# A change to a kernel

A Trainium2 kernel in raw Bass. Each change is traced through the code before it is run; then its result is given, and at the end why.

## The inputs

From the reference program:

~~~python
D_MODEL = 1024
BATCH = 1
SEQ = 256
DEPTH = 2
DEC_BATCH = 8
DEC_SEQ = 1
PAST_LEN = 1024
PAGE_SIZE = 128
N_A_LAYERS = DEPTH // 2
N_B_LAYERS = DEPTH - N_A_LAYERS
D_PLE = 256
D_FF = 2816
EPS = 1e-6
SSM_EXPAND = 2
D_INNER = SSM_EXPAND * D_MODEL
SSM_HEAD_DIM = 64
SSM_HEADS = D_INNER // SSM_HEAD_DIM
SSM_GROUPS = 8
HEADS_PER_GROUP = SSM_HEADS // SSM_GROUPS
D_STATE = 128
CONV_W = 4
CONV_DIM = D_INNER + 2 * SSM_GROUPS * D_STATE
SSD_CHUNK = 128
ATT_HEAD_DIM = 64
ATT_HEADS = D_MODEL // ATT_HEAD_DIM
ATT_KV_HEADS = 4
ATT_GROUP = ATT_HEADS // ATT_KV_HEADS
WINDOW = 128
Q_BLOCK = 128
ROPE_THETA = 10000.0
kernel_name = "yoco_mamba2_swa_sink_macaron_decoder_step"
F32 = jnp.float32
~~~

The reference program's inputs, by name, type and shape:

~~~text
x_prompt: float32 [1, 256, 1024]
x_sample: float32 [8, 1, 1024]
state_ssm: float32 [1, 8, 32, 64, 128]
state_conv: float32 [1, 8, 3, 4096]
cache_k: float32 [8, 128, 4, 64]
cache_v: float32 [8, 128, 4, 64]
p_prompt: float32 [2, 1, 256, 256]
p_sample: float32 [2, 8, 1, 256]
ffn1_norm: float32 [2, 1024]
ffn1_wi: float32 [2, 1024, 5632]
ffn1_wo: float32 [2, 2816, 1024]
mix_norm: float32 [2, 1024]
ffn2_norm: float32 [2, 1024]
ffn2_wi: float32 [2, 1024, 5632]
ffn2_wo: float32 [2, 2816, 1024]
ple_norm: float32 [2, 1024]
ple_gate: float32 [2, 1024, 1024]
ple_proj: float32 [2, 256, 1024]
ssm_in: float32 [1, 1024, 6176]
ssm_conv_w: float32 [1, 4, 4096]
ssm_conv_b: float32 [1, 4096]
ssm_dt_bias: float32 [1, 32]
ssm_a_log: float32 [1, 32]
ssm_d: float32 [1, 32]
ssm_norm: float32 [1, 2048]
ssm_out: float32 [1, 2048, 1024]
kv_norm: float32 [1024]
w_kv: float32 [1024, 512]
k_norm: float32 [64]
w_q: float32 [1, 1024, 1024]
q_norm: float32 [1, 64]
attn_sinks: float32 [1, 16]
w_o: float32 [1, 1024, 1024]
~~~

## The kernel

This version passes the check below. Parts that the changes do not touch are left out, as marked.

~~~python
from contextlib import ExitStack
import numpy as np
import concourse.bass as bass
from concourse import mybir
F32 = mybir.dt.float32
F32R = mybir.dt.float32r
ACT = mybir.ActivationFunctionType
ALU = mybir.AluOpType
AX = mybir.AxisListType
P = 128
D = 1024
KT = D // P
T = 256
SEQS = 8
N = T + SEQS
FT = 2816 // P
EPS = 1e-6
HEADS = 32
XT = 16
# ... lines 20 to 22 left out
AH = 16
RING = 4
UNIT = KT * P
# ... lines 26 to 28 left out
STAGES = [("f1i0", 2 * FT), ("f1o0", FT), ("sin", 49), ("sout", XT), ("f2i0", 2 * FT), ("pp0", 2), ("f2o0", FT), ("pg0", 8),
          ("f1i1", 2 * FT), ("kv", 4), ("f1o1", FT), ("q", 8), ("pp1", 2), ("o", 8), ("f2i1", 2 * FT), ("f2o1", FT), ("pg1", 8)]
NU = sum(n for _, n in STAGES)
U0 = {}
for _name, _n in STAGES:
    U0[_name] = sum(n for _, n in STAGES[:len(U0)])
A0, _a = {}, 0
for _name, _n in STAGES:
    A0[_name] = _a
    if not (_name[:3] in ("f1o", "f2o") or _name in ("sout", "o")):
        _a += 4 * _n if _name[:2] == "pp" else _n
A0["end"] = _a
BSTAGE = {"f1o0": 0, "sout": 1, "f2o0": 2, "f1o1": 3, "o": 4, "f2o1": 5}
NORM = {"f1i0": 0, "sin": 1, "f2i0": 2, "pg0": 3, "f1i1": 4, "q": 5, "f2i1": 6, "pg1": 7}
POOLED = ["sin", "f2i0", "pg0", "f1i1", "q", "f2i1", "pg1"]
XREADY = {"f1i0": 0, "sin": 8, "f2i0": 16, "pg0": 24, "f1i1": 32, "q": 40, "f2i1": 48, "pg1": 56}
HREADY = {"f1o0": 0, "sout": FT, "f2o0": FT + XT, "f1o1": 2 * FT + XT, "o": 3 * FT + XT, "f2o1": 3 * FT + XT + 8}
C_ID, C_TRI, C_ONE, C_BLK, C_ROT, C_COS, C_SIN, C_MASK = 0, 128, 256, 384, 512, 640, 640 + N, 640 + 2 * N
C_IND, C_SEL = C_MASK + 384, C_MASK + 388
# ... lines 48 to 57 stand in the diff
SIN = [("dt", 0)] + [("z", _t) for _t in Z_FIRST]
for _g in range(G):
    SIN += [("conv", 4 * _g + _k) for _k in range(4)] + [("z", _t) for _t in Z_AFTER[_g]]
CONV_TILE = [t_ for _g in range(G) for t_ in (16 + _g, 24 + _g, 2 * _g, 2 * _g + 1)]
LAST_CONV = [SIN.index(("conv", 4 * _g + 3)) for _g in range(G)]
# ... lines 63 to 81 left out
def late_unit(n):
    if n < 17:
        return U0["f2i0"] + 10 + 2 * n
    if n < 40:
# ... lines 86 to 91 stand in the diff
POOL_SQUARES = 3
def squares(stage):
    return 8 * NORM[stage] - POOL_SQUARES
def unit(base, i, j):
    return base + j + 4 * i, (base + j) // RING + i, (base + j) % RING
def trunk_kernel(nc, weights, xT, g1, pT, cst, vec, convst, ssm0, kcT, vc_in, ck, cv,
# ... lines 98 to 100 left out
    with ExitStack() as ctx:
        def sb(name, shape, dt=F32):
            return ctx.enter_context(nc.sbuf_tensor(name, shape, dt))
        def sem(name):
            return ctx.enter_context(nc.semaphore(name))
        raw = sb("raw", [P, RING, UNIT])
# ... lines 107 to 112 left out
        with nc.sbuf_tensor("under", [P, 2 * FT * N], F32) as under:
            h0buf = [under[:, o:o + 2048] for o in (0, 8 * N, 22 * N)]
            xraw = under[:, 16 * N:16 * N + 4 * 268].rearrange("p (k n) -> p k n", k=4)
            cbb = [under[:, 16 * N + 1072 + 256 * b:16 * N + 1328 + 256 * b] for b in range(2)]
            ones0, eps0, gain0 = under[:, 43 * N:43 * N + P], under[:, 43 * N + P:43 * N + P + 1], under[:, 43 * N + 132:43 * N + 132 + KT]
            isc = under[:, 40 * N:40 * N + 256]
            crow = under[:, 40 * N + 256:40 * N + 512]
            c_pad = [under[:, 40 * N + 512 + 258 * b:40 * N + 770 + 258 * b] for b in range(2)]
            late_b5 = under[:, 36 * N:36 * N + 2048]
            probs = [under[:, 8 * N + 768 * b:8 * N + 768 * b + 768].rearrange("p (b n) -> p b n", b=2) for b in range(2)]
            spread_q = under[:, 30 * N:35 * N]
            probs_t = [under[:, 8 * N + 1536 + 768 * b:8 * N + 2304 + 768 * b].rearrange("p (b n) -> p b n", b=2) for b in range(2)]
        hh = sb("hh", [P, FT, N], F32R)
        hl = sb("hl", [P, FT, N], F32R)
        xact = sb("xact", [P, CT, N])
        with nc.sbuf_tensor("xh2", [P, KT, N], F32R) as xh2, nc.sbuf_tensor("xl2", [P, KT, N], F32R) as xl2:
            pass
        zs = sb("zs", [P, XT, N])
        ph = sb("ph", [P, 2, N], F32R)
        pl = sb("pl", [P, 2, N], F32R)
        gu = sb("gu", [P, 4, N])
        rstd = sb("rstd", [P, N])
        cs = sb("cs", [P, NC_])
        vs = sb("vs", [P, NV])
# ... lines 137 to 139 left out
        bank = [ctx.enter_context(nc.psum_tensor(f"bank{b}", [P, 512], F32)) for b in range(4)]
# ... lines 141 to 144 left out
        ident, tri, ones = cs[:, C_ID:C_ID + P], cs[:, C_TRI:C_TRI + P], cs[:, C_ONE:C_ONE + P]
        eps = cs[:, C_EPS:C_EPS + 1]
        blk, rot = cs[:, C_BLK:C_BLK + P], cs[:, C_ROT:C_ROT + P]
        cosT, sinT, mask = cs[:, C_COS:C_COS + N], cs[:, C_SIN:C_SIN + N], cs[:, C_MASK:C_MASK + 384]
        sq3 = sq[:, :].rearrange("p (k n) -> p k n", k=KT)
        raw_landed = [sem(f"raw_landed{s}") for s in range(RING)]
        hi_ready = sem("hi_ready")
        lo_ready = sem("lo_ready")
        unit_used = sem("unit_used")
        a_free = sem("a_free")
# ... lines 155 to 243 left out
        k_sum = sem("k_sum")
        k_std = sem("k_std")
        k_norm = sem("k_norm")
        k_cos = sem("k_cos")
# ... lines 248 to 253 stand in the diff
        r_ready = sem("r_ready")
        q_cos = sem("q_cos")
        q_sin = sem("q_sin")
        roped = sem("roped")
# ... lines 258 to 313 left out
        guf = gu[:, :, :].rearrange("p k n -> p (k n)")
# ... lines 315 to 320 left out
        pj = [[xact[:, j, :] for j in range(8)], [zs[:, j, :] for j in range(8)]]
        qf, kf, vf = xact[:, 0:8, :], xact[:, 8:10, :], xact[:, 10:12, :]
        xf = xact[:, :, :].rearrange("p k n -> p (k n)")
        vtok = xf[:, 12 * N:12 * N + 512].rearrange("p (c n) -> p c n", c=2)
        kc = xf[:, 14 * N:14 * N + 2048].rearrange("p (k s w) -> p k s w", k=2, s=SEQS)
        vc = xf[:, 22 * N:22 * N + 2048].rearrange("p (s n) -> p s n", s=SEQS)
        o32 = zs[:, 8, 0:KT * SEQS].rearrange("p (k s) -> p k s", k=KT)
        sq_dec = zs[:, 8, 64:192]
# ... lines 329 to 334 stand in the diff
        r4, row_r, nsink = small[:, 56:88], small[:, 88:89], small[:, 96:128]
        u5, minus_half, m5, row_m = small[:, 400:405], small[:, 405:410], small[:, 410:415], small[:, 414:415]
        dS = small[:, 128:128 + 129]; dP = small[:, 260:260 + 129]
        own_k = [small[:, 416 + 16 * b:432 + 16 * b].rearrange("p (k s) -> p k s", k=2) for b in range(2)]
# ... lines 339 to 345 left out
        def _(sp):
            sp.dma_start(gain0, g1).then_inc(gain_landed, 16)
            for h in range(4):
                sp.dma_start(x[:, 2 * h:2 * h + 2, :], xT[:, 2 * h:2 * h + 2, :]).then_inc(x_pair[h], 16)
                if h == 0:
                    for u in range(2):
                        sp.dma_start(raw[:, u, 0:HALF], weights[u, :, 0:HALF]).then_inc(half_landed[u], 16)
                if h == 1:
                    for u in range(2):
                        sp.dma_start(raw[:, u, HALF:UNIT], weights[u, :, HALF:UNIT]).then_inc(raw_landed[u], 16)
            for u in range(2, 2 * RING):
                if u >= RING:
                    sp.wait_ge(lo_ready, u - RING + 1)
                sp.dma_start(raw[:, u % RING, :], weights[u]).then_inc(raw_landed[u % RING], 16)
                if u == RING + 1:
# ... lines 361 to 370 stand in the diff
            for m in range(KT):
                sp.wait_ge(x_final, KT + m + 1)
                sp.dma_start(y_out[:, m, :], x[:, m, :]).then_inc(stored, 16)
            sp.wait_ge(stored, 16 * KT)
        @block.tensor
        def _(pe):
            pe.sem_inc(unit_used, RING)
# ... lines 378 to 386 left out
            def unit_a(stage, i, j, b_wait=None, x_wait=False, rh=xh, rl=xl, kv_wait=False, banks=4):
                u, _, s = unit(U0[stage], i, j)
                out = bank[(A0[stage] + j) % banks]
                pe.wait_ge(lo_ready, u + 1)
                pe.wait_ge(a_free, A0[stage] + j + 4 * i + 5 - banks)
                if b_wait is not None:
                    pe.wait_ge(b_free, 8 * b_wait + (A0[stage] + j) % 4 + 1)
# ... lines 394 to 399 left out
                mm.then_inc(unit_used, 1)
            def sums(stage, b_wait=None):
# ... lines 402 to 414 left out
                pe.matmul(bank[4][:, 0:N], ones0 if stage == "f1i0" else ones, sq3[:, 0, :], start=True, stop=True).then_inc(sums_done, 1)
            def unit_pair(stage, b_wait, sums_inside=True, rh=xh, rl=xl):
                u = U0[stage]
                banks_ = [(A0[stage] + j) % 4 for j in range(2)] if stage not in ("sin", "q") else [0, 1]
                for j in range(2):
                    pe.wait_ge(a_free, A0[stage] + j + 1)
                    if b_wait is not None:
                        pe.wait_ge(b_free, 8 * b_wait + banks_[j] + 1)
                pe.wait_ge(lo_ready, u + 2)
                if stage == "f1i1":
# ... lines 425 to 434 left out
                    mm.then_inc(unit_used, 2)
# ... lines 436 to 442 left out
                mm.then_inc(unit_used, 2)
            def first_units(stage, b_wait, rh=xh, rl=xl):
                if stage == "f1i0":
                    pe.wait_ge(a_free, A0[stage] + 2)
                    for k in range(KT):
                        pe.wait_ge(xl_ready, XREADY[stage] + k + 1)
                        for j in range(2):
                            if k == 0:
                                pe.wait_ge(first_lo, j + 1)
                            if k == KT // 2:
                                pe.wait_ge(lo_ready, j + 1)
                            mm = split_products(bank[j][:, 0:N], j, k, rh[:, k, :], rl[:, k, :], k == 0, k == KT - 1)
                    mm.then_inc(unit_used, 2)
# ... lines 456 to 468 left out
            def query_unit(t, tiles=range(KT)):
                u = U0["q"] + t
                pe.wait_ge(lo_ready, u + 1)
                if t < 3:
                    pe.wait_ge(b_free, 8 * 3 + QUERY_BANK[t] + 1)
                else:
                    pe.wait_ge(a_free, A0["q"] + t + 3)
                for k in tiles:
                    mm = split_products(bank[QUERY_BANK[t]][:, 0:N], u % RING, k, xh[:, k, :], xl[:, k, :], k == 0, k == KT - 1)
                if KT - 1 in tiles:
                    mm.then_inc(unit_used, 1)
            def key_sums():
                pe.wait_ge(k_sq, 2)
                pe.wait_ge(b_free, 8 * 2 + 7)
                pe.matmul(bank[5][:, 0:N], blk, gu[:, 0, :], start=True, stop=True)
                pe.matmul(bank[6][:, 0:N], blk, gu[:, 1, :], start=True, stop=True).then_inc(k_sum, 1)
            def key_turn():
# ... lines 486 to 488 left out
                pe.matmul(bank[7][:, 0:N], rot, kf[:, 1, :], start=True, stop=True).then_inc(k_rot, 1)
                for c in range(2):
                    for n_ in range(2):
                        mm = pe.transpose(bank[5][:, 256 * c + 128 * n_:256 * c + 128 * n_ + 128], vf[:, n_, 128 * c:128 * c + 128], ident)
# ... lines 493 to 499 stand in the diff
                else:
                    pe.wait_ge(q_sin, t)
                if t == PAIRS - 1:
                    pe.wait_ge(dec_sq, 1)
# ... lines 504 to 511 stand in the diff
                    pe.wait_ge(mask_ready, 1)
                    pe.wait_ge(k_roped, 2)
                    pe.wait_ge(v_tok, 1)
                else:
# ... lines 516 to 520 left out
                for b in range(2):
                    pe.matmul(bank[4 + b][:, 128:384], qf[halves[b], t, 128:256], kf[halves[b], t // 4, 0:256], start=False, stop=False, skip_group_check=True)
                for b in range(2):
                    mm = pe.matmul(bank[4 + b][:, 0:128], qf[halves[b], t, 0:128], kf[halves[b], t // 4, 0:128], start=False, stop=True, skip_group_check=True)
                mm.then_inc(s_done, 1)
            def transposes(t):
# ... lines 527 to 529 left out
                if t == PAIRS - 1:
                    pe.wait_ge(a_free, A0["pp1"] + 4 + 1 + 4)
# ... lines 532 to 535 left out
            def weighted_sum(t):
                pe.wait_ge(p_read, t + 1)
                if t == 0:
                    pe.wait_ge(a_free, A0["q"] + 3 + 4)
# ... lines 540 to 551 left out
            def decode_scores():
                pe.wait_ge(cache_in, 32)
                pe.wait_ge(a_free, A0["pp1"] + 2 + 4)
# ... lines 555 to 582 left out
            def unit_b(stage, u, s, kt, where, order, first, hready):
                pe.wait_ge(lo_ready, u + 1)
# ... lines 585 to 587 left out
                for m in order:
                    if first and stage == "f2o0" and m >= 4:
                        pe.wait_ge(a_free, A0["pp0"] + m - 4 + 1 + 4)
                    if first and stage == "f2o0" and m < 4:
                        pe.wait_ge(a_free, A0["pp0"] + FIRST_EMBED_BANK.index(m) + 1 + 4)
                    elif first and m == 0 and stage != "o":
                        pe.wait_ge(a_free, A0[where] + 4)
                    if first and m == 5 and stage == "f1o1":
                        pe.wait_ge(k_std, 1)
                    if first and stage == "o":
                        if m in (4, 5):
                            pe.wait_ge(a_free, A0["pp1"] + (5, 6)[m - 4] + 1 + 4)
                        elif m == 6:
                            pe.wait_ge(p_read, PAIRS)
                        elif m == 2:
                            pe.wait_ge(a_free, A0["f2i1"] + 4)
# ... lines 604 to 606 left out
                mm.then_inc(unit_used, 1)
            def sout_part(j, tiles, last=False):
                pe.wait_ge(lo_ready, U0["sout"] + j + 1)
# ... lines 610 to 612 left out
                if last:
                    mm.then_inc(unit_used, 1)
            def stage_b(stage, n, after, begun=0):
# ... lines 616 to 628 left out
                pe.wait_ge(lo_ready, U0[stage] + n)
# ... lines 630 to 635 left out
                mm.then_inc(unit_used, 2)
            def embed(stage, layer):
                pe.wait_ge(pl_ready, layer + 1)
                for j in range(2):
                    u, _, s = unit(U0[stage], 0, j)
                    pe.wait_ge(lo_ready, u + 1)
                    for m in range(4):
                        if j == 0:
                            if m == 1:
                                pe.wait_ge(dtx_row, 1)
                            pe.wait_ge(a_free, A0[stage] + 1)
                        else:
                            pe.wait_ge(a_free, A0[stage] + m + 1)
                        for k in range(2):
                            mm = split_products(bank[FIRST_EMBED_BANK[4 * j + m]][:, 0:N], s, 2 * m + k, ph[:, k, :], pl[:, k, :], k == 0, k == 1)
                        mm.then_inc(unit_used if m == 3 else pj_done, 1)
            def embed_piece(n):
                j, m = n // 4, n % 4
                pe.wait_ge(pl_ready, 2)
                pe.wait_ge(lo_ready, U0["pp1"] + j + 1)
                if n < 2:
                    pe.wait_ge(a_free, A0["q"] + 7 + n + 4)
                elif n == 2:
                    pe.wait_ge(q_sin, PAIRS)
                elif n in (3, 7):
                    pe.wait_ge(a_free, A0["pp1"] + (3 if n == 3 else 4) + 4)
                elif n == 4:
                    pe.wait_ge(p_read, PAIRS - 1)
                else:
                    pe.wait_ge(s_exp, PAIRS)
                for k in range(2):
                    mm = split_products(bank[EMBED_BANK[n]][:, 0:N], (U0["pp1"] + j) % RING, 2 * m + k, ph[:, k, :], pl[:, k, :], k == 0, k == 1)
                mm.then_inc(unit_used if m == 3 else pj_done, 1)
# ... lines 669 to 748 left out
            def sin_unit(j):
                u, _, s = unit(U0["sin"], 0, j)
                out = bank[sin_bank(j)]
                pe.wait_ge(lo_ready, u + 1)
                if j < 7:
                    pe.wait_ge(b_free, sin_bank(j) + 1)
                else:
                    pe.wait_ge(a_free, A0["sin"] + (j - 2 if j < 9 else j + 3))
                for k in range(KT):
                    mm = split_products(out[:, 0:N], s, k, xh[:, k, :], xl[:, k, :], k == 0, k == KT - 1)
                mm.then_inc(unit_used, 1)
# ... lines 760 to 811 left out
            pe.wait_ge(a_free, A0["f2i0"] + 4)
# ... lines 813 to 880 left out
        def _(act):
            steps = [0]
            def round_unit(u, q, s):
                act.wait_ge(raw_landed[s], q * 16 + 16)
                act.wait_ge(unit_used, u + 1)
                act.activation(whi[:, s, :], raw[:, s, :], ACT.Copy).then_inc(hi_ready, 1)
# ... lines 887 to 911 left out
            def high_x(m, gain, xh=xh):
                act.activation(xh[:, m, :], x[:, m, :], ACT.Copy, scale=vs[:, gain + m:gain + m + 1]).then_inc(xh_ready, 1)
            def square_x(m):
                act.activation(sq3[:, m, :], x[:, m, :], ACT.Square).then_inc(sq_ready, 1)
# ... lines 916 to 928 left out
            def ffn_in(stage, out, ffn, aside=None, late_work=False, spread=None):
                def silu(i, p):
                    act.wait_ge(a_free, A0[stage] + 4 * i + 2 * p + 1 + 4)
                    act.activation(gu[:, 2 * p, :], gu[:, 2 * p, :], ACT.Silu).then_inc(silu_done, 1)
                def round_h(i, p):
                    act.wait_ge(h_ready, FT * ffn + 2 * i + p + 1)
                    dst = hh[:, 2 * i + p, :] if isinstance(i, int) else hh[:, bass.ds(2 * i + p, 1), :].rearrange("p a n -> p (a n)")
                    act.activation(dst, gu[:, 2 * p + 1, :], ACT.Copy).then_inc(hh_ready, 1)
# ... lines 937 to 977 left out
            def gates(gate, layer, gain):
                root(gate)
                act.preload_act_table(ACT.Sigmoid)
                for j in range(KT + 2):
                    if j < KT:
                        if j < 6 or gain is None:
                            ahead(gate, 0, j)
                        act.wait_ge(a_free, A0[gate] + j + 1 + 4)
                        act.activation(gu[:, j % 4, :], gu[:, j % 4, :], ACT.Sigmoid).then_inc(sig_done, 1)
# ... lines 987 to 999 left out
            for m in range(KT):
# ... lines 1001 to 1003 left out
                if m == 1:
                    for u in range(2):
                        act.wait_ge(half_landed[u], 16)
                        act.activation(whi[:, u, 0:HALF], raw[:, u, 0:HALF], ACT.Copy).then_inc(first_hi, 1)
                if m == 3:
                    for u in range(2):
                        act.wait_ge(raw_landed[u], 16)
                        act.activation(whi[:, u, HALF:UNIT], raw[:, u, HALF:UNIT], ACT.Copy).then_inc(hi_ready, 1)
# ... lines 1012 to 1023 left out
            act.activation(avec[:, :], vs[:, V_ALOG:V_ALOG + 1], ACT.Exp).then_inc(dt_a_step, 1)
            act.wait_ge(a_free, A0["sin"] + 1 + 4)
            act.activation(xact[:, 9, 0:66], xact[:, 8, 0:66], ACT.Abs, bias=vs[:, V_DTB:V_DTB + 1]).then_inc(dt_a_step, 1)
            act.activation(xact[:, 10, 0:66], xact[:, 8, 0:66], ACT.Relu, bias=vs[:, V_DTB:V_DTB + 1]).then_inc(dt_a_step, 1)
# ... lines 1028 to 1030 left out
            def tap_last(s_, c):
                act.wait_ge(a_free, A0["sin"] + s_ + 1 + 4)
                act.activation(xact[:, CONV_TILE[c], 0:T], xraw[:, c % 4, 3:3 + T], ACT.Identity,
                               scale=vs[:, V_CW + 3 * CT + c:V_CW + 3 * CT + c + 1], bias=vs[:, V_CB + c:V_CB + c + 1]).then_inc(conv_first, 1)
# ... lines 1035 to 1037 left out
            def zsilu(s_, t):
                act.wait_ge(a_free, A0["sin"] + s_ + 1 + 4)
                act.activation(zs[:, t, :], zs[:, t, :], ACT.Silu).then_inc(z_silu, 1)
# ... lines 1041 to 1049 left out
            def select(k):
# ... lines 1051 to 1055 left out
                act.activation(diffLg[k % 2], diffL[c].bitcast(F32), ACT.Copy, scale=cs[:, C_SEL + g:C_SEL + g + 1]).then_inc(ssd_sel, 1)
# ... lines 1057 to 1068 left out
            def high_z(t):
                act.wait_ge(gn_ready, t + 1)
                act.activation(hh[:, t, :], zs[:, t, :], ACT.Copy).then_inc(hh_ready, 1)
# ... lines 1072 to 1082 left out
            for s_ in range(SLOTS):
                kind, i = SIN[s_] if s_ < len(SIN) else ("", 0)
                last, li = SIN[s_ - 1] if 0 < s_ <= len(SIN) else ("", 0)
# ... lines 1086 to 1142 left out
                for g in groups:
# ... lines 1144 to 1146 left out
                    act.activation(gsq[:, :, :], zs[:, 2 * g:2 * g + 2, :], ACT.Square).then_inc(gated_sq, 1)
# ... lines 1148 to 1175 left out
            def kv_high(m):
                act.activation(xh[:, m, :], x[:, m, :], ACT.Copy, scale=vs[:, G_KV + m:G_KV + m + 1]).then_inc(kvh_ready, 1)
            ffn_in("f1i1", "f1o1", 2, late_work=True, spread=kv_high)
            for j in range(4):
                ahead("kv", 0, j)
                if j < 2:
                    act.wait_ge(a_free, A0["kv"] + j + 1 + 4)
                    act.activation(gu[:, j, :], kf[:, j, :], ACT.Square).then_inc(k_sq, 1)
            act.wait_ge(k_sum, 1)
            act.activation(gu[:, 2, :], bank[5][:, 0:N], ACT.Sqrt, scale=1.0 / 64, bias=eps)
            act.activation(gu[:, 3, :], bank[6][:, 0:N], ACT.Sqrt, scale=1.0 / 64, bias=eps).then_inc(k_std, 1)
# ... lines 1187 to 1189 left out
            def embed_copy(n):
                j, m = n // 4, n % 4
                if n == 0:
                    act.wait_ge(a_free, A0["pp1"] + 4)
                if m < 3:
                    act.wait_ge(pj_done, 3 * (2 + j) + m + 1)
                else:
                    act.wait_ge(unit_used, U0["pp1"] + j + 1 + RING)
                act.activation(pj[1][n], bank[EMBED_BANK[n]][:, 0:N], ACT.Copy).then_inc(a_free, 1)
            def query_square(t):
                act.wait_ge(unit_used, U0["q"] + t + 1 + RING)
# ... lines 1201 to 1203 left out
                act.activation(sq3[:, t, :], bank[QUERY_BANK[t]][:, 0:N], ACT.Square).then_inc(head_sq, 1)
                act.activation(qf[:, t, :], bank[QUERY_BANK[t]][:, 0:N], ACT.Copy).then_inc(a_free, 1)
# ... lines 1206 to 1224 left out
            def decode_exp():
                act.wait_ge(dec_a_go, 1)
                act.activation(dP, dS, ACT.Exp, bias=dm[:, 1:2], accum_out=dm[:, 2:3])
                act.activation(dm[:, 3:4], dm[:, 1:2], ACT.Exp, bias=vs[:, V_SINKD:V_SINKD + 1]).then_inc(dec_a, 1)
# ... lines 1229 to 1281 left out
        def _(dve):
            steps = [0]
            def low_unit(u, q, s):
                dve.wait_ge(hi_ready, u + 1)
                dve.tensor_tensor(wlo[:, s, :], raw[:, s, :], whi[:, s, :].bitcast(F32), ALU.subtract).then_inc(lo_ready, 1)
# ... lines 1287 to 1301 left out
            def add_b(stage, n, scale, gain, after):
                b = BSTAGE[stage]
                for m in range(KT):
                    if m < 7:
                        dve.wait_ge(b_done, 7 * b + m + 1)
                    else:
                        dve.wait_ge(unit_used, U0[stage] + n + RING)
# ... lines 1309 to 1318 left out
            def take(dst, stage, j, i=0):
                dve.wait_ge(unit_used, U0[stage] + j + 4 * i + 1 + RING)
                src = bank[sin_bank(j) if stage == "sin" else QUERY_BANK[j] if stage == "q" else (A0[stage] + j) % 4]
                dve.tensor_tensor(dst, src[:, 0:N], rstd[:, :], ALU.mult).then_inc(a_free, 1)
            def ffn_in(stage, out, ffn, aside=None, late_groups=0, spread=None):
# ... lines 1324 to 1327 left out
                def hidden(i, p):
                    dve.wait_ge(silu_done, FT * ffn + 2 * i + p + 1)
                    dve.wait_ge(a_free, A0[stage] + 4 * i + 2 * p + 2 + 4)
                    dve.tensor_tensor(gu[:, 2 * p + 1, :], gu[:, 2 * p, :], gu[:, 2 * p + 1, :], ALU.mult).then_inc(h_ready, 1)
                def low_h(i, p):
                    dve.wait_ge(hh_ready, HREADY[out] + 2 * i + p + 1)
                    one = (lambda a: a[:, 2 * i + p, :]) if isinstance(i, int) else (lambda a: a[:, bass.ds(2 * i + p, 1), :].rearrange("p a n -> p (a n)"))
                    dve.tensor_tensor(one(hl), gu[:, 2 * p + 1, :], one(hh).bitcast(F32), ALU.subtract).then_inc(hl_ready, 1)
# ... lines 1336 to 1378 left out
            def embed(stage, layer):
                for j in range(2):
                    for m in range(4):
                        if m < 3:
                            dve.wait_ge(pj_done, 3 * (2 * layer + j) + m + 1)
                        else:
                            dve.wait_ge(unit_used, U0[stage] + j + 1 + RING)
                        dve.tensor_copy(pj[layer][4 * j + m], bank[FIRST_EMBED_BANK[4 * j + m]][:, 0:N]).then_inc(a_free, 1)
# ... lines 1387 to 1407 left out
            def low_kv(m):
                dve.wait_ge(kvh_ready, m + 1)
                dve.scalar_tensor_tensor(out=xl[:, m, :], in0=x[:, m, :], scalar=vs[:, G_KV + m:G_KV + m + 1],
# ... lines 1411 to 1414 left out
            def key_norm():
                dve.wait_ge(k_std, 1)
                link(dve, dve_step, steps, dve.reciprocal(gu[:, 2:4, :], gu[:, 2:4, :]))
                for j in range(2):
                    dve.scalar_tensor_tensor(out=kf[:, j, :], in0=kf[:, j, :], scalar=vs[:, V_KN:V_KN + 1], in1=gu[:, 2 + j, :],
                                             op0=ALU.mult, op1=ALU.mult).then_inc(k_norm, 1)
            def key_rope():
                dve.wait_ge(k_rot, 1)
                dve.tensor_tensor(gu[:, 2, :], bank[6][:, 0:N], sinT, ALU.mult)
                link(dve, dve_step, steps, dve.tensor_tensor(gu[:, 3, :], bank[7][:, 0:N], sinT, ALU.mult))
                dve.wait_ge(k_cos, 2)
                for j in range(2):
                    dve.tensor_tensor(kf[:, j, :], gu[:, j, :], gu[:, 2 + j, :], ALU.add).then_inc(k_roped, 1)
            def rope_sin(t):
                dve.wait_ge(rot_done, t + 1)
                if t == 0:
# ... lines 1431 to 1440 stand in the diff
                dve.tensor_tensor(qf[:, t, :], gu[:, t % 2, :], gu[:, 2 + t % 2, :], ALU.add).then_inc(roped, 1)
            dve.sem_inc(a_free, 4)
            dve.memset(hh[:, 0, :].bitcast(F32), 0.0).then_inc(warm_ready, 1)
            dve.wait_ge(gain_landed, 16)
            for m in range(KT):
# ... lines 1446 to 1450 left out
                if m == 1:
                    for u in range(2):
                        dve.wait_ge(first_hi, u + 1)
                        dve.tensor_tensor(wlo[:, u, 0:HALF], raw[:, u, 0:HALF], whi[:, u, 0:HALF].bitcast(F32), ALU.subtract).then_inc(first_lo, 1)
                if m == 3:
                    for u in range(2):
                        dve.wait_ge(hi_ready, u + 1)
                        dve.tensor_tensor(wlo[:, u, HALF:UNIT], raw[:, u, HALF:UNIT], whi[:, u, HALF:UNIT].bitcast(F32), ALU.subtract).then_inc(lo_ready, 1)
            low_unit(*unit(0, 0, 2))
            rest = sq3[:, POOL_SQUARES, :]
            for m in range(POOL_SQUARES + 1, KT):
                dve.wait_ge(sq_ready, m - POOL_SQUARES + 1)
                link(dve, dve_step, steps, dve.tensor_tensor(rest, rest, sq3[:, m, :], ALU.add))
            dve.wait_ge(first_part, 1)
            dve.tensor_tensor(sq3[:, 0, :], sq3[:, 0, :], rest, ALU.add).then_inc(first_sum, 1)
# ... lines 1466 to 1474 left out
            def dt_take():
                dve.wait_ge(unit_used, U0["sin"] + 1 + RING)
# ... lines 1477 to 1479 left out
                ins.then_inc(a_free, 1)
# ... lines 1481 to 1590 left out
            def low_z(t):
                dve.wait_ge(hh_ready, HREADY["sout"] + t + 1)
                dve.tensor_tensor(hl[:, t, :], zs[:, t, :], hh[:, t, :].bitcast(F32), ALU.subtract).then_inc(hl_ready, 1)
            def gate(g):
# ... lines 1595 to 1597 left out
                dve.tensor_tensor(zs[:, 2 * g:2 * g + 2, :], zs[:, 2 * g:2 * g + 2, :], xact[:, 2 * g:2 * g + 2, :], ALU.mult).then_inc(gated, 1)
# ... lines 1599 to 1604 left out
            for s_ in range(SLOTS):
                kind, i = SIN[s_] if s_ < len(SIN) else ("", 0)
                last, li = SIN[s_ - 1] if 0 < s_ <= len(SIN) else ("", 0)
# ... lines 1608 to 1692 left out
            def decode_products():
                dve.wait_ge(roped, PAIRS)
# ... lines 1695 to 1699 left out
            def decode_maxima():
                dve.wait_ge(dec_p, 1)
                dve.wait_ge(r_ready, PAIRS)
# ... lines 1703 to 1797 left out
        def _(pool):
            steps = [0]
            def add_squares(stage):
                n = 7 * POOLED.index(stage)
                first = squares(stage)
                for m in range(1, KT):
                    pool.wait_ge(sq_ready, first + m + 1)
                    if m > 1:
                        pool.wait_ge(sq_pair, n + m - 1)
                    pool.tensor_tensor(sq3[:, 0, :], sq3[:, 0, :], sq3[:, m, :], ALU.add).then_inc(sq_pair, 1)
# ... lines 1808 to 1816 left out
            pool.wait_ge(unit_used, 6 + RING)
            pool.dma_start(k_old, ck).then_inc(old_out, 16)
            pool.wait_ge(unit_used, 14 + RING)
# ... lines 1820 to 1844 left out
            def tail_copy(s_, c):
                pool.wait_ge(a_free, A0["sin"] + s_ + 1 + 4)
# ... lines 1847 to 1914 left out
            def late_load(q):
# ... lines 1916 to 1918 left out
                if q == 5:
                    pool.wait_ge(unit_used, U0["pg0"] + RING)
                    add_squares("f1i1")
                pool.dma_start(late_b(q), dtx_rows[q:q + 1, :].to_broadcast([P, SEQS * 256])).then_inc(late_b_in[q % 2], 16)
            def late_piece(n):
# ... lines 1924 to 1926 left out
                pool.wait_ge(unit_used, late_unit(n) + RING)
# ... lines 1928 to 1948 left out
            late_load(5)
            for n in range(40, 8 * SEQS):
                late_piece(n)
            for b in range(2):
# ... lines 1953 to 1958 stand in the diff
                pool.tensor_tensor(gu[:, j, :], kf[:, j, :], cosT, ALU.mult).then_inc(k_cos, 1)
            pool.wait_ge(unit_used, U0["f1o1"] + 4 + RING)
            pool.dma_start(kc, kcT).then_inc(cache_in, 16)
            pool.wait_ge(unit_used, U0["f1o1"] + 12 + RING)
            pool.dma_start(vc, vc_in).then_inc(cache_in, 16)
            link(pool, pool_step, steps, pool.memset(spread_q[:, 0:1024], 0.0))
            add_squares("q")
            pool.wait_ge(sq_pair, 7 * POOLED.index("q") + 7)
            pool.tensor_copy(mean_dec.rearrange("p (r s i) -> p r s i", s=SEQS, i=4), sq3[:, 0, T:N].unsqueeze(1).unsqueeze(3).to_broadcast([P, 4, SEQS, 4])).then_inc(dec_mean, 1)
            def query_cos(t):
                pool.wait_ge(a_free, A0["q"] + t + 1 + 4)
                if t >= 2:
                    pool.wait_ge(roped, t - 1)
                pool.tensor_tensor(gu[:, t % 2, :], qf[:, t, :], cos_q, ALU.mult).then_inc(q_cos, 1)
            def inverse_root(r, m, u, n, done):
                link(pool, pool_step, steps, pool.tensor_tensor(r, m, minus_half[:, 0:n], ALU.pow))
# ... lines 1975 to 1983 left out
            for b in range(2):
                ins = pool.tensor_scalar(own_k[b], kf[:, :, T:N], blk[:, 64 * b:64 * b + 1], None, ALU.mult)
            ins.then_inc(dec_key, 1)
            def spread_queries(kp):
                pool.wait_ge(roped, 4 * kp + 4)
                for b in range(2):
                    c_ = 512 * kp + 32 * b
                    ins = pool.tensor_scalar(spread_q[:, c_:c_ + 68 * SEQS].rearrange("p (s w) -> p s w", w=68)[:, :, 0:4],
                                             qf[:, 4 * kp:4 * kp + 4, T:N].rearrange("p i s -> p s i"), blk[:, 64 * b:64 * b + 1], None, ALU.mult)
                ins.then_inc(dec_q, 1)
            for t in range(PAIRS - 1):
# ... lines 1995 to 2000 left out
                if t == 5:
                    pool.wait_ge(head_sq, PAIRS)
# ... lines 2003 to 2007 left out
            pool.wait_ge(m_ready, PAIRS)
# ... lines 2009 to 2023 left out
def ffn_units(wi):
    return in_a(wi).reshape(2, FT, P, UNIT).transpose(1, 0, 2, 3).reshape(2 * FT, P, UNIT)
def in_b(w):
    return w.reshape(-1, P, UNIT)
def proj_units(w):
    return w.reshape(2, P, 2, 4, P).transpose(2, 1, 3, 0, 4).reshape(2, P, UNIT)
def columns(v):
    return v.reshape(-1, P).T
def constants():
    c = np.zeros((P, NC_), np.float32)
    k, m = np.arange(P)[:, None], np.arange(P)[None, :]
# ... lines 2035 to 2039 left out
    pos = np.concatenate([np.arange(T), np.full(SEQS, 1024)]).astype(np.float32)
    inv = np.float32(10000.0) ** (-np.arange(32, dtype=np.float32) / np.float32(32))
    ang = (pos[None, :] * inv[:, None]).astype(np.float32)[np.arange(P) % 32]
    c[:, C_COS:C_COS + N] = np.cos(ang)
    c[:, C_SIN:C_SIN + N] = np.sin(ang)
    far = np.float32(-1e30)
    c[:, C_MASK:C_MASK + 128] = np.where(m <= k, 0, far)
    c[:, C_MASK + 128:C_MASK + 256] = np.where(m >= k, 0, far)
    c[:, C_MASK + 256:C_MASK + 384] = np.where(m <= k, 0, far)
    c[:, C_IND:C_IND + 4] = k % 4 == np.arange(4)[None, :]
# ... lines 2050 to 2055 stand in the diff
    import concourse.bacc as bacc
    from concourse.bass_utils import run_bass_kernel_spmd
    a = {k: np.asarray(v) for k, v in inputs.items()}
    perm = [(2 * (t // 4) + b) * 4 + t % 4 for t in range(KT) for b in range(2)]
    ssm_in = a["ssm_in"][0]
    conv_units, z_units = in_a(ssm_in[:, 2048:6144]), in_a(ssm_in[:, 0:2048])
    weights = np.concatenate([
        ffn_units(a["ffn1_wi"][0]), in_b(a["ffn1_wo"][0]),
        in_a(np.tile(ssm_in[:, 6144:6176], (1, 4))), *[(conv_units[CONV_TILE[i]] if kind == "conv" else z_units[i])[None] for kind, i in SIN[1:]],
# ... lines 2065 to 2067 left out
        in_a(a["w_q"][0].reshape(D, AH, 64)[:, perm].reshape(D, D)), proj_units(a["ple_proj"][1]), in_b(a["w_o"][0].reshape(AH, 64, D)[perm].reshape(D, D)),
        ffn_units(a["ffn2_wi"][1]), in_b(a["ffn2_wo"][1]), in_a(a["ple_gate"][1]),
    ])
    assert weights.shape == (NU, P, UNIT)
    rows = lambda p, s: np.concatenate([p, s])
    fm = lambda r: r.T.reshape(-1, P, r.shape[0]).transpose(1, 0, 2)
    xT = fm(rows(a["x_prompt"][0], a["x_sample"][:, 0]))
    pT = np.stack([fm(rows(a["p_prompt"][l, 0], a["p_sample"][l, :, 0])) for l in range(2)])
    v = [columns(a[n][l]) for n in ("ffn1_norm", "mix_norm", "ffn2_norm", "ple_norm") for l in range(2)] + [columns(a["kv_norm"])]
    v += [columns(a["ssm_conv_w"][0, k])[:, CONV_TILE] for k in range(4)] + [columns(a["ssm_conv_b"][0])[:, CONV_TILE]]
    v += [columns(np.repeat(a["ssm_d"][0], 64)), columns(a["ssm_norm"][0])]
    v += [np.tile(a["ssm_a_log"][0], 4)[:, None], np.tile(a["ssm_dt_bias"][0], 4)[:, None]]
    v += [np.tile(a["k_norm"], 2)[:, None], np.tile(a["q_norm"][0], 2)[:, None]]
# ... lines 2081 to 2086 stand in the diff
    ssm0 = a["state_ssm"][0].reshape(SEQS, G, 4, 64, P).transpose(1, 4, 0, 2, 3).reshape(G, P, SEQS * 256)
    ck = a["cache_k"].reshape(SEQS, WINDOW, 256)
    cv = a["cache_v"].reshape(SEQS, WINDOW, 256)
    kcT = a["cache_k"].reshape(SEQS, WINDOW, 2, 2, 64).transpose(3, 4, 2, 0, 1).reshape(P, 2, SEQS, WINDOW)
    vcT = cv.transpose(1, 0, 2)
    nc = bacc.Bacc("TRN2", target_bir_lowering=False, num_devices=1)
    arrays = {"weights": weights, "xT": xT, "g1": columns(a["ffn1_norm"][0]), "pT": pT, "cst": constants(), "vec": vec, "convst": convst, "ssm0": ssm0,
              "kcT": kcT, "vcT": vcT, "ck": ck, "cv": cv}
    arrays = {k: np.ascontiguousarray(v_) for k, v_ in arrays.items()}
# ... lines 2096 to 2100 left out
    trunk_kernel(nc, i["weights"], i["xT"], i["g1"], i["pT"], i["cst"], i["vec"], i["convst"], i["ssm0"], i["kcT"], i["vcT"],
                 i["ck"][:, 1:, :], i["cv"][:, 1:, :], *outs.values())
    r = run_bass_kernel_spmd(nc, [arrays], core_ids=[0]).results[0]
    o = {k: np.asarray(r["out_" + k]) for k in shapes}
    y = o["y"].transpose(2, 1, 0).reshape(N, D)
    ssm_p = o["ssm_p"].reshape(P, HEADS, 64).transpose(1, 2, 0)[None, None]
    place = np.argsort(CONV_TILE)
    conv_t, conv_h = o["conv_t"][:, place], o["conv_h"][:, place]
    conv_p = conv_t[:, :, 0:3].transpose(2, 1, 0).reshape(1, 1, 3, CT * P)
    heads = lambda t: t.reshape(2, 64, 2, -1).transpose(3, 2, 0, 1).reshape(-1, 4, 64)
# ... lines 2111 to 2116 left out
~~~

## The check

Each version is built for the chip and then run in the instruction-level simulator with its race detector on. The run must end, and the outputs must be finite and agree with the reference within bounds. A version can fail by a data race, a semaphore race, a deadlock, NaN or inf, wrong values, a read of memory that it has not written, or a refusal by the build. The simulator fills memory that was never written with NaN and refuses most reads of bytes that still belong to an earlier tile.

## Change 1, to the kernel above

~~~diff
--- before.py
+++ after.py
@@ -48,10 +48,12 @@
 C_EPS = C_SEL + G
 C_WIN = C_EPS + 1
 C_EPQ = C_WIN + 38
-NC_ = C_EPQ + 1
+C_SGN = C_EPQ + 1
+NC_ = C_SGN + 1
 G_F1, G_MIX, G_F2, G_PLE, G_KV = 0, 16, 32, 48, 64
 V_CW, V_CB, V_D, V_NG, V_ALOG, V_DTB, V_KN, V_QN, V_SINKD, V_SINK = 72, 200, 232, 248, 264, 265, 266, 267, 268, 269
-NV = 269 + AH
+V_QS = 269 + AH
+NV = V_QS + 1
 DT_STEPS = 15
 Z_FIRST = [0, 1, 2]
 Z_AFTER = {0: [3, 4], 1: [5], 2: [6], 3: [7], 4: [8], 5: [9], 6: [10], 7: [11, 12, 13, 14, 15]}
@@ -86,6 +88,7 @@
         return U0["pp0"] + n - 17
     return U0["f1i1"] + 4 + 5 * (n - 40) // 3
 PAIRS = 8
+Q_ROUNDS = [U0["q"] // RING, (U0["q"] + 6 + PAIRS) // RING + 1]
 QUERY_BANK = [0, 1, 3, 1, 0, 1, 0, 1]
 EMBED_BANK = [0, 1, 2, 2, 6, 4, 5, 2]
 FIRST_EMBED_BANK = [4, 5, 6, 7] + [(A0["pp0"] + _m) % 4 for _m in range(4)]
@@ -248,6 +251,7 @@
         k_rot = sem("k_rot")
         k_roped = sem("k_roped")
         q_gains = sem("q_gains")
+        q_swapped = [sem("q_swapped0"), sem("q_swapped1")]
         mask_ready = sem("mask_ready")
         rot_done = sem("rot_done")
         m_ready = sem("m_ready")
@@ -329,6 +333,7 @@
         mean_dec = zs[:, 9, 8:136]
         eps4 = zs[:, 9, 0:4]
         cos_q, rot_q = xact[:, 30, :], xact[:, 31, 0:P]
+        q_swap, sin_q = [zs[:, 10 + b, :] for b in range(2)], zs[:, 12, :]
         mask_all = hl[:, 17:19, :].rearrange("p k n -> p (k n)")[:, 0:384]
         mx, nmx, esi, es, rs, rr = ([small[:, 8 * n_ + 4 * b:8 * n_ + 4 * b + 4] for b in range(2)] for n_ in range(6))
         m4 = [small[:, 48 + 4 * b:52 + 4 * b] for b in range(2)]
@@ -361,10 +366,25 @@
                     sp.dma_start(cs[:, :], cst).then_inc(init, 16)
                     sp.dma_start(convs, convst).then_inc(init, 16)
                     sp.dma_start(vs[:, :], vec).then_inc(w_init, 16)
-            with sp.Fori(2, NU // RING) as i:
-                for s in range(RING):
-                    sp.wait_ge(lo_ready, i * RING + (s - RING + 1))
-                    sp.dma_start(raw[:, s, :], weights[bass.ds(i * RING + s, 1)].rearrange("u p n -> p (u n)")).then_inc(raw_landed[s], 16)
+            def load_rounds(first, last):
+                with sp.Fori(first, last) as i:
+                    for s in range(RING):
+                        sp.wait_ge(lo_ready, i * RING + (s - RING + 1))
+                        sp.dma_start(raw[:, s, :], weights[bass.ds(i * RING + s, 1)].rearrange("u p n -> p (u n)")).then_inc(raw_landed[s], 16)
+            def swap_query(t):
+                sp.wait_ge(a_free, A0["q"] + t + 1 + 4)
+                if t >= 4:
+                    sp.wait_ge(q_sin, t - 1)
+                for b in range(4):
+                    to, fr = 32 * b, 32 * (b ^ 1)
+                    sp.dma_start(q_swap[t % 2][to:to + 32, :], qf[fr:fr + 32, t, :]).then_inc(q_swapped[t % 2], 16)
+            load_rounds(2, Q_ROUNDS[0])
+            for u in range(Q_ROUNDS[0] * RING, Q_ROUNDS[1] * RING):
+                if u - 6 - U0["q"] in range(2, PAIRS):
+                    swap_query(u - 6 - U0["q"])
+                sp.wait_ge(lo_ready, u - RING + 1)
+                sp.dma_start(raw[:, u % RING, :], weights[u]).then_inc(raw_landed[u % RING], 16)
+            load_rounds(Q_ROUNDS[1], NU // RING)
             for u in range(NU // RING * RING, NU):
                 sp.wait_ge(lo_ready, u - RING + 1)
                 sp.dma_start(raw[:, u % RING, :], weights[u]).then_inc(raw_landed[u % RING], 16)
@@ -493,7 +513,8 @@
                 mm.then_inc(v_tr, 1)
             def turn(t):
                 pe.wait_ge(head_sq, t + 1)
-                pe.wait_ge(a_free, A0["q"] + t + 1 + 4)
+                if t < 2:
+                    pe.wait_ge(a_free, A0["q"] + t + 1 + 4)
                 if t == 0:
                     pe.wait_ge(b_free, 8 * 3 + 3)
                     pe.wait_ge(q_gains, 1)
@@ -504,8 +525,10 @@
                     pe.matmul(bank[2][:, 300:301], sq_dec, ones[:, 0:1], start=True, stop=False)
                     pe.matmul(bank[2][:, 300:301], mean_dec, cs[:, C_EPQ:C_EPQ + 1], start=False, stop=True)
                 for c in range(2):
-                    pe.matmul(bank[2][:, 264 + 2 * c:266 + 2 * c], sq3[:, t, 128 * c:128 * c + 128], blk[:, 0:P:64], start=True, stop=True)
-                pe.matmul(bank[2][:, 0:N], rot_q, qf[:, t, :], start=True, stop=True).then_inc(rot_done, 1)
+                    mm = pe.matmul(bank[2][:, 264 + 2 * c:266 + 2 * c], sq3[:, t, 128 * c:128 * c + 128], blk[:, 0:P:64], start=True, stop=True)
+                if t < 2:
+                    mm = pe.matmul(bank[2][:, 0:N], rot_q, qf[:, t, :], start=True, stop=True)
+                mm.then_inc(rot_done, 1)
             def scores(t):
                 pe.wait_ge(roped, t + 1)
                 if t == 0:
@@ -1431,10 +1454,14 @@
                     dve.wait_ge(k_roped, 2)
                 if t >= 2:
                     dve.wait_ge(r_ready, t - 1)
+                    dve.wait_ge(q_swapped[t % 2], 64 * (t // 2))
                 if t == PAIRS - 1:
                     dve.tensor_scalar(row_m, bank[2][:, 300:301], 64 * EPS * EPS, None, ALU.add)
                 dve.tensor_tensor(m5[:, 0:4] if t == PAIRS - 1 else m4[t % 2], bank[2][:, 264:268], eps4, ALU.add).then_inc(m_ready, 1)
-                dve.tensor_tensor(gu[:, 2 + t % 2, :], bank[2][:, 0:N], sinT, ALU.mult).then_inc(q_sin, 1)
+                if t < 2:
+                    dve.tensor_tensor(gu[:, 2 + t % 2, :], bank[2][:, 0:N], sinT, ALU.mult).then_inc(q_sin, 1)
+                else:
+                    dve.tensor_tensor(gu[:, 2 + t % 2, :], q_swap[t % 2], sin_q, ALU.mult).then_inc(q_sin, 1)
             def rope_add(t):
                 dve.wait_ge(q_cos, t + 1)
                 dve.wait_ge(q_sin, t + 1)
@@ -1953,6 +1980,7 @@
                 pool.wait_ge(late_out[b], 16 * SEQS // 2)
             link(pool, pool_step, steps, pool.memset(minus_half, -0.5))
             pool.tensor_scalar(cos_q, cosT, vs[:, V_QN:V_QN + 1], None, ALU.mult)
+            pool.tensor_scalar(sin_q, sinT, vs[:, V_QS:V_QS + 1], cs[:, C_SGN:C_SGN + 1], ALU.mult, ALU.mult)
             pool.tensor_scalar(rot_q, rot, vs[:, V_QN:V_QN + 1], None, ALU.mult).then_inc(q_gains, 1)
             for j in range(2):
                 pool.wait_ge(k_norm, j + 1)
@@ -2050,6 +2078,7 @@
     c[:, C_SEL:C_SEL + G] = k % HEADS // 4 == np.arange(G)[None, :]
     c[:, C_EPS] = EPS
     c[:, C_EPQ] = 64 * EPS / D
+    c[:, C_SGN] = np.where(np.arange(P) % 64 < 32, -1.0, 1.0)
     c[:, C_WIN:C_WIN + 38] = np.arange(38)[None, :] == 18 + k // 64
     return c
 def kernel(**inputs):
@@ -2081,6 +2110,7 @@
     sinks = a["attn_sinks"][0]
     v += [sinks[[(2 * kp + b) * 4 + i for kp in range(2) for b in range(2) for _ in range(SEQS) for i in range(4)]][:, None]]
     v += [np.broadcast_to(sinks[perm][None, :], (P, AH))]
+    v += [np.tile(a["q_norm"][0].reshape(2, 32)[::-1].reshape(64), 2)[:, None]]
     vec = np.concatenate(v, axis=1)
     assert vec.shape == (P, NV)
     convst = a["state_conv"][0].reshape(SEQS, 3, CT, P).transpose(3, 2, 1, 0)[:, CONV_TILE]
~~~

### Trace

1. Hunks in order.
 - Constants: `C_SGN` adds one column to `cs`; `V_QS` adds one to `vs`.
 - `Q_ROUNDS` splits the SP weight loop.
 - `q_swapped` adds two semaphores.
 - `q_swap` is `zs` tiles 10 and 11, and `sin_q` is `zs` tile 12.
 - SP: `load_rounds`, `swap_query(t)` for t = 2..7, and an unrolled middle of the unit loads.
 - PE `turn`: the `a_free` wait and the `rot_q` matmul remain only for t < 2, and `rot_done` moves to the last matmul issued.
 - DVE `rope_sin`: waits on `q_swapped`; for t >= 2 it multiplies `q_swap` by `sin_q`.
 - Pool writes `sin_q`. The host fills the sign column and the half-swapped `q_norm` column.

2. Unit numbers. Summing `STAGES` gives U0: kv 251, f1o1 255, q 277, pp1 285, o 287, and NU = 369. `Q_ROUNDS` = [277//4, 291//4+1] = [69, 73]. The first Fori loads units 8..275, the unrolled part 276..291, the second Fori 292..367, and the tail 368. No unit is skipped or repeated. Slot `u % RING` matches s in each part, and the wait `u - RING + 1` is the same value as in the loop. The swap for t sits at u = 283+t, so 285..290, all inside the unrolled range.

3. Are the new columns laid out correctly? `V_SINK` is 269 with 16 columns, so `V_QS` = 285. The new entry is appended last in `v`, giving 286 = NV. `C_EPQ` = 1603, so `C_SGN` = 1604 and `NC_` = 1605. `c` has `NC_` columns and the DMA fills the whole of `cs`. SBUF grows by 8 bytes per partition. Several allocations are left out, so no total can be formed.

4. Is the arithmetic the same? Angles use `np.arange(P) % 32`, so the pair of partition d is d XOR 32. The four DMAs copy block b^1 to block b: 0 and 1 exchange, 2 and 3 exchange. `q_swap[m]` is therefore q[partner]. The scalar at m is the reversed-halves norm, which is the norm of the partner. The sign is -1 where m % 64 < 32, the usual rotate-half sign. The contents of `rot` are left out; `rot_q` scales its contraction row by the partner's norm, which agrees with `V_QS`. Full 128-partition columns are covered because of the tile by 2.

5. The swap's source. ACT writes `qf[:, t, :]` and increments `a_free`. SP waits `A0["q"] + t + 1 + 4`, with 4 being the initial increment, so copies 0..t are complete. The next writer is `rope_add(t)`. It waits `q_sin` t+1, and that instruction on DVE came after `wait_ge(q_swapped[t % 2], 64 * (t // 2))`, so the read has finished before the overwrite. Pool's `query_cos(t)` also only reads.

6. Semaphore counts. Each swap issues four DMAs of 16, thus 64. For t=2 the wait is 64 on semaphore 0; t=3, 64 on semaphore 1; t=4, 128; t=7, 192 on semaphore 1. Could increments of swap 4 help satisfy the wait for swap 2? The Trainium skill's page on DMA warns of two DMAs in flight sharing a semaphore. Swap 4 is issued only after `q_sin` >= 3, meaning `rope_sin(2)` has passed its 64 wait and finished. Within one swap the full 64 is awaited, so no partial count is used.

7. Reuse of the destination. `q_swap[0]` is read by `rope_sin(2)`, whose completion is `q_sin` = 3. Swap 4 waits t-1 = 3. At t=7 the wait is 6, the completion of `rope_sin(5)`, reader of the same half. The guard is exact.

8. Can SP deadlock? At swap t, units up to 282+t are already issued, and load 283+t stands behind it. Could the producer of `a_free` for q t need unit 283+t rounded first? `round_unit(283+t)` needs unit 279+t used, which is query t+2. `query_unit(t+2)` waits `a_free` at A0q+t+5, precisely after copy t. For t = 6 that unit is pp1's first, which needs `q_sin` 8. No cycle there.
 The other gate is `q_sin`. At t=4, load 287 waits for `rope_sin(2)`; rounding 287 needs q6 used. A cycle would require ACT or DVE to handle 287 before the third turn. At t=5, load 288 likewise needs q7 used. At t=6 and 7, units 289 and 290 need 285 and 286 used, after `embed_piece(2)` and its wait `q_sin, PAIRS`. The driver order for the first two cases is left out.
 In the reverse direction, SP reaches swap t after load 282+t, which needs unit 278+t lowered. That is query t+1; for t=7 it is unit 285, whose rounding needs only q4 used. Its place relative to `rope_sin(t)` on DVE is left out as well; the rounding distance seen at the start (three units ahead) would put it earlier.

9. PE `turn` without the `a_free` wait. For t >= 2 it reads `sq3[:, t, :]`, covered by `head_sq`, and `blk` (at t = 7 also `sq_dec` and `mean_dec`, behind its `dec_sq` wait, with constant columns of `cs`); it no longer reads `qf`. `query_unit` has its own `a_free` waits. `scores(t)` waits `roped`, which follows `q_cos` and so the copy. Visible users do not lose an order through the removed wait.

10. Bank 2. DVE reads columns 264:268 in the `m_ready` instruction, then issues the `q_sin` one, which for t >= 2 does not touch PSUM. PE's `turn(t+1)` waits `q_sin` t+1. Could that fire with the PSUM read still outstanding? The PSUM page of the Trainium skill gives ScalarE and VectorE queues as strict FIFO, and the `q_sin` instruction sits behind the PSUM reader, so its completion covers that read. At t=7 the `row_m` read precedes it too. `embed_piece(2)` waits `q_sin` 8 before taking the bank. Columns 264:268 are written by the two `c` matmuls, and `rot_done` rides on the last. Columns 0:264 are no longer read, so nothing unwritten is consumed.

11. `sin_q` visibility. Pool writes it before `rot_q`, whose increment is `q_gains`. The skill's GPSIMD page says consecutive Pool instructions are no barrier between cores; however, each core finishes its share of `sin_q` before its share of `rot_q`, and the increment needs all eight. `turn(0)` waits `q_gains`, and `rope_sin` waits `rot_done`, so DVE is ordered. The operands are SBUF fp32 with two [P,1] fp32 scalars.

12. Are `zs` tiles 10..12 free? Visible users then are tiles 0..7 (`pj[1]`), 8 (`o32`, `sq_dec`) and 9 (`mean_dec`, `eps4`). The gated z values were consumed at sout. Pool's write follows both `late_out` waits and a wait on f1i1 units. Views in the omitted lines, including `late_b`, cannot be excluded. For the SP write, DVE's `key_rope` waits `k_cos`, issued after those late waits; its placement before query 2 is not shown.

13. The DMA shape is [32, 264] fp32 on both sides, with partitions in dim 0 and a contiguous row: legal.

14. Weighing. No certain fault appears. The residual risks are a hidden view on `zs` 10..12 and hidden placement of unit lowering against `rope_sin`. The riskiest new access is the reuse of `q_swap`, closed by `sp.wait_ge(q_sin, t - 1)`, with the `qf` overwrite closed by the `q_swapped` wait. The forecast is a pass.

Verdict before the run: it passes the check (chance of passing: 80 in 100).

### Result

The version failed with a data race.

~~~text
RaceCondition: Single-core race (core 0)
WRITE(zs) without proper synchronization with prior op READ(xl2) which is PE instruction #6345, but this WRITE is only synchronized with PE instructions through #6307.
Prior Instruction I-4102 :  PE Matmult out=[dt.float32@bank0_set:[[512, 128], [1, 264]]] in=[dt.float32r@xl2_set+1056:[[2112, 128], [1, 264]], dt.float32r@whi_set+2560:[[4096, 128], [1, 128]]] start_tensor_calc=False stop_tensor_calc=False tile_size=(128, 128) tile_position=(0, 0) 
Current Instruction I-11000 :  PL TensorScalarPtr out=[dt.float32@zs_set+3168:[[4224, 128], [1, 264]]] in=[dt.float32@cs_set+904:[[1605, 128], [1, 264]], dt.float32@vs_set+285:[[286, 128], [1, 1]], dt.float32@cs_set+1604:[[1605, 128], [1, 1]]] op0=AluOpType.mult reverse0=False op1=AluOpType.mult reverse1=False apply_transpose=False is_tensor_scalar_addr=False is_scalar_tensor_tensor=False is_tensor_tensor_scan=False negate_second_output=False 
~~~

## Trying a fix

The Pool write at `zs_set+3168` is tile 12, `sin_q`. `xh2` and `xl2` are allocated and released just before `zs`, so `zs` tiles 8 to 15 lie on `xl2`: 3168 - 2112 = 1056, its tile 4, which PE #6345 reads. The weight offset 2560 is slot 2, k = 4. Unit 250 = `U0["f1i1"]` + 43, the last of f1i1, has slot 2. Pool's last `late_unit(63)` is 207 + 42 = 249, so its wait proves only units through 248 used, likely #6307. The added `sin_q` line therefore writes while units 249 and 250 may still read `xl2`. The repair must supply completion of f1i1 before that write; a wait there keeps the layout. The swaps into tiles 10 and 11 already follow `a_free` of query copies.

~~~diff
--- before.py
+++ after.py
@@ -1981,4 +1981,5 @@
             link(pool, pool_step, steps, pool.memset(minus_half, -0.5))
             pool.tensor_scalar(cos_q, cosT, vs[:, V_QN:V_QN + 1], None, ALU.mult)
+            pool.wait_ge(unit_used, U0["kv"] + RING)
             pool.tensor_scalar(sin_q, sinT, vs[:, V_QS:V_QS + 1], cs[:, C_SGN:C_SGN + 1], ALU.mult, ALU.mult)
             pool.tensor_scalar(rot_q, rot, vs[:, V_QN:V_QN + 1], None, ALU.mult).then_inc(q_gains, 1)
~~~

`unit_used` starts at `RING`, so 251 + 4 means units 0 to 250 are finished, including every f1i1 read of `xl2`. The wait should not close a cycle: Pool's late pieces precede it, and the work it delays, `q_gains` and `k_cos`, is needed only after kv begins. The count stays below the later `f1o1` waits. Remaining risks are a left-out user of `zs` 10 to 12 and the left-out order of unit rounding around the turns. Chance of passing: 83 in 100.

The patched version passed the check.

The run confirms that the wait before `sin_q` closes the race and that no other fault stood behind it in this check; the patched version was not run on a chip. It cures the fault. Pool's `rot_q` can no longer overlap the last two f1i1 units; the `k_cos` work after it already waited for `k_norm`, which follows kv. Moving `sin_q` and `rot_q` below `pool.wait_ge(unit_used, U0["f1o1"] + 4 + RING)` is another place to mend (not run).

## Why change 1 failed

The rule comes from the code and the message: a write must be ordered after the last read of the same bytes, under whatever name; against a read on another engine, that takes a wait that covers it. Before the change, no printed line wrote `zs` tile 12 in this window, and the nearby `mean_dec` write to tile 9 stands behind `U0["f1o1"] + 12 + RING`. The skill says engines synchronize only through semaphores, so a chip may feed overwritten activations to the matmul (not run).

The trace in hindsight. Step 12 failed. It listed users by the name `zs` ("Are `zs` tiles 10..12 free?") and never visited the `xh2`/`xl2` allocation printed just above `zs`. It also accepted "a wait on f1i1 units" without counting how many units that wait covers. That f1i1 reads the second pair was inferable, since `kv_high` is passed to that stage as `spread` and overwrites `xh` during it.

Step 12's order for the SP write was weak too: it rested on `key_rope`, while the order that holds comes from the query copies. Step 14 ranked `q_swap` reuse as riskiest and missed the Pool write.

The unit, semaphore and deadlock counts of steps 2, 6, 7 and 8 recount correctly.

To carry over. When a scratch operand is placed in a buffer allocated after a closed `with nc.sbuf_tensor` block, list the users of the same bytes under the earlier names, and count whether the writer's waits reach the last use of those bytes on every other engine.
